# A change to a kernel

A Trainium2 kernel in Tile for eight cores. Each change is traced through the code before it is run; then its result is given, and at the end why.

## The inputs

From the reference program:

~~~python
D_MODEL = 1024
BATCH = 1
SEQ = 1024
DEPTH = 1
GRID_W = 64
N_ATT_HEADS = 8
ATT_HEAD_DIM = 64
D_ATT = N_ATT_HEADS * ATT_HEAD_DIM
WIN_H_MAX = 8
WIN_W = 16
Q_BLOCK_W = 16
KV_BLOCK_W = Q_BLOCK_W + WIN_W
N_COL_BLOCKS = GRID_W // Q_BLOCK_W
D_REC = D_MODEL
N_REC_BLOCKS = 16
REC_BLOCK = D_REC // N_REC_BLOCKS
CONV_W = 4
LRU_C = 8.0
N_DIR = 2
D_FF = 4 * D_MODEL
EPS = 1e-6
D_IN = 3 * D_ATT + 2 * D_REC + 2 * D_MODEL
SPLITS = [int(v) for v in np.cumsum([D_ATT, D_ATT, D_ATT, D_REC, D_REC, D_MODEL])]
kernel_name = "hybrid_natten_rglru_gated_encoder"
_drawn_inputs = setup_float32
def setup_float32(seed: int = 0) -> dict:
    key = jax.random.key(0)
    ks = jax.random.split(key, 20)
    f32 = jnp.float32
    nrm = lambda k, shape, fan_in: jax.random.normal(k, shape, f32) * (fan_in ** -0.5)
    x = jax.random.normal(ks[0], (BATCH, SEQ, D_MODEL), f32)
    ln1_g = 1.0 + 0.05 * jax.random.normal(ks[1], (DEPTH, D_MODEL), f32)
    w_in = nrm(ks[2], (DEPTH, D_MODEL, D_IN), D_MODEL)
    b_in = 0.02 * jax.random.normal(ks[3], (DEPTH, D_IN), f32)
    rpb = 0.02 * jax.random.normal(ks[4], (DEPTH, N_ATT_HEADS, 2 * WIN_H_MAX - 1, 2 * WIN_W - 1), f32)
    w_att_o = nrm(ks[5], (DEPTH, D_ATT, D_MODEL), D_ATT)
    conv_w = nrm(ks[6], (DEPTH, CONV_W, D_REC), CONV_W)
    conv_b = 0.02 * jax.random.normal(ks[7], (DEPTH, D_REC), f32)
    w_rg_a = nrm(ks[8], (DEPTH, N_DIR, N_REC_BLOCKS, REC_BLOCK, REC_BLOCK), REC_BLOCK)
    b_rg_a = 0.02 * jax.random.normal(ks[9], (DEPTH, N_DIR, D_REC), f32)
    w_rg_i = nrm(ks[10], (DEPTH, N_DIR, N_REC_BLOCKS, REC_BLOCK, REC_BLOCK), REC_BLOCK)
    b_rg_i = 0.02 * jax.random.normal(ks[11], (DEPTH, N_DIR, D_REC), f32)
    a_c = jax.random.uniform(ks[12], (DEPTH, N_DIR, D_REC), f32, 0.9, 0.999)
    a0 = a_c ** (1.0 / LRU_C)
    lru_lambda = jnp.log(a0) - jnp.log1p(-a0)
    w_rec_o = nrm(ks[13], (DEPTH, D_REC, D_MODEL), D_REC)
    w_out = nrm(ks[14], (DEPTH, D_MODEL, D_MODEL), D_MODEL)
    ln2_g = 1.0 + 0.05 * jax.random.normal(ks[15], (DEPTH, D_MODEL), f32)
    w_ff1 = nrm(ks[16], (DEPTH, D_MODEL, D_FF), D_MODEL)
    w_ff2 = nrm(ks[17], (DEPTH, D_FF, D_MODEL), D_FF)
    lnf_g = 1.0 + 0.05 * jax.random.normal(ks[18], (D_MODEL,), f32)
    return {"x": x, "ln1_g": ln1_g, "w_in": w_in, "b_in": b_in, "rpb": rpb,
            "w_att_o": w_att_o, "conv_w": conv_w, "conv_b": conv_b,
            "w_rg_a": w_rg_a, "b_rg_a": b_rg_a, "w_rg_i": w_rg_i, "b_rg_i": b_rg_i,
            "lru_lambda": lru_lambda, "w_rec_o": w_rec_o, "w_out": w_out,
            "ln2_g": ln2_g, "w_ff1": w_ff1, "w_ff2": w_ff2, "lnf_g": lnf_g}
def setup_float32(seed=0):
    import zlib
    import numpy as np
    out = dict(_drawn_inputs(seed))
    spreads = {}
    factors = {'rpb': 37.053, 'b_rg_a': 34.065, 'b_rg_i': 25.203}
    for name, (base, spread) in spreads.items():
        noise = np.random.default_rng([zlib.crc32(name.encode()), seed]).standard_normal(out[name].shape)
        drawn = base * np.exp(spread * noise) if base else spread * noise
        out[name] = __import__('jax').numpy.asarray(drawn.astype(out[name].dtype))
    for name, factor in factors.items():
        out[name] = (out[name] * factor).astype(out[name].dtype)
    return out
def setup_inputs():
    return {k: jnp.asarray(v).astype(jnp.bfloat16) for k, v in setup_float32(0).items()}
~~~

## The kernel

This version passes the check below. Lines that stand in the diff are not repeated here, as marked.

~~~python
import concourse.bass as bass
from concourse import mybir
from concourse.masks import make_identity
from concourse.replica_groups import get_cc_xor_peer_info
BF = mybir.dt.bfloat16
F32 = mybir.dt.float32
AF = mybir.ActivationFunctionType
OP = mybir.AluOpType
AX = mybir.AxisListType
C8 = ("core_a", "core_b", "hbm")
EPS = 1e-6
NEG = -1e30
def input_shard_spec():
    return {
        "x": (None, C8, None),
        "rpb": (None, C8, None, None),
        "conv_w": (None, None, C8),
        "conv_b": (None, C8),
        "w_rg_a": (None, None, C8, None, None),
        "b_rg_a": (None, None, C8),
        "w_rg_i": (None, None, C8, None, None),
        "b_rg_i": (None, None, C8),
        "lru_lambda": (None, None, C8),
        "w_ff1": (None, None, "hbm"),
        "w_ff2": (None, "hbm", None),
    }
def kernel(tc, ins, outs):
    nc = tc.nc
    G = [list(range(8))]
    V, S, T, P = nc.vector, nc.scalar, nc.tensor, nc.gpsimd
    import contextlib
    es = contextlib.ExitStack()
    with es:
        es.enter_context(tc.manual_schedule())
        wp = es.enter_context(tc.sbuf_pool(name="wp", bufs=1))
        wm = es.enter_context(tc.sbuf_pool(name="wm", bufs=1))
        keep = es.enter_context(tc.sbuf_pool(name="keep", bufs=1))
        psum = es.enter_context(tc.psum_pool(name="psum", bufs=4))
        dram = es.enter_context(tc.tile_pool(name="dram", bufs=1, space=bass.MemoryType.DRAM))
        ph1 = tc.sbuf_pool(name="ph1", bufs=1)
        p1 = ph1.__enter__()
        def bank(name):
            return psum.tile([128, 512], F32, tag="bank", name=name)
        def scbank(name):
            return psum.tile([128, 512], F32, tag="sc", bufs=4, name=name)
        def after(inst, other):
# ... lines 47 to 53 stand in the diff
        xs = keep.tile([128, 1024], BF, name="xs")
        ident = keep.tile([128, 128], BF, name="ident")
        ident2 = keep.tile([128, 128], BF, name="ident2")
        cols = keep.tile([128, 48], F32, name="cols")
        halfc = keep.tile([128, 48], F32, name="halfc")
        ssq = keep.tile([128, 8], F32, name="ssq")
        epst = keep.tile([128, 1], F32, name="epst")
        quart = keep.tile([128, 1], F32, name="quart")
        bq8 = keep.tile([128, 1], F32, name="bq8")
        sp = keep.tile([128, 4, 2], F32, name="sp")
        n4 = keep.tile([128, 2], F32, name="n4")
        sm = keep.tile([128, 8, 4], F32, name="sm")
        fin = keep.tile([128, 8], F32, name="fin")
        pair = keep.tile([128, 128], F32, name="pair")
        rows1 = p1.tile([8, 128], BF, name="rows1")
        rows = p1.tile([48, 128], BF, name="rows")
        diagr = p1.tile([128, 128], BF, name="diagr")
        junk = p1.tile([128, 1024], BF, name="junk")
        zero = p1.tile([128, 512], BF, name="zero")
# ... lines 73 to 82 stand in the diff
        qT = p1.tile([64, 1024], BF, name="qT")
        kT = p1.tile([64, 1024], BF, name="kT")
# ... lines 85 to 91 stand in the diff
        wu = p1.tile([128, 1024], F32, name="wu")
        uc = p1.tile([128, 1024], BF, name="uc")
        gy = p1.tile([128, 1024], BF, name="gy")
        rec = p1.tile([128, 1024], BF, name="rec")
        wi = [p1.tile([128, 8, 128], BF, name=f"wi{s}") for s in range(4)]
        hT = [p1.tile([128, 8, 256], BF, name=f"hT{j}") for j in range(4)]
        gt = [junk, p1.tile([128, 1024], BF, name="gt1")]
        watt = wm.tile([128, 4, 1024], BF, name="watt", offset=0)
        wrec = wm.tile([128, 8, 1024], BF, name="wrec", offset=8192)
        wout = wm.tile([128, 8, 1024], BF, name="wout", offset=24576)
        w1 = [wp.tile([128, 8, 512], BF, name=f"w1_{m}") for m in range(4)]
        tb = dram.tile([4, 16, 15, 32], BF, name="tb")
        neg = rec[0:64, 0:480]
        V.memset(neg, NEG)
        V.memset(epst[:], EPS)
        V.memset(rows[:], 0.0)
        V.memset(zero[:], 0.0)
        V.memset(quart[:], 0.25)
        V.memset(upad[:, 0:2], 0.0)
        V.memset(upad[:, 1026:1028], 0.0)
        nc.scalar.dma_start(out=xs[:], in_=ins["x"][0])
        nc.scalar.dma_start(out=rows1[:], in_=ins["ln1_g"][0].rearrange("(a c) -> a c", c=128))
        pid = nc.sync.partition_id()
        make_identity(nc, ident[:])
        S.activation(fin[:, 0:1], epst[:], AF.Sqrt)
        w_in = ins["w_in"][0].rearrange("(k p) c -> p k c", p=128)
        w_big = w_in[:, :, 1536:5632].rearrange("p k (s c) -> p k s c", s=4)
        w_qkv = w_in[:, :, 0:1536].rearrange("p k (s c) -> p k s c", s=3)
        b_in = ins["b_in"]
        bqkv = b_in[:, 0:1536].rearrange("o (s c) -> o s c", s=3)
        nc.sync.dma_start(out=wi[0][:], in_=w_big[:, :, 0, bass.ds(pid * 128, 128)])
# ... lines 123 to 129 stand in the diff
        nc.gpsimd.dma_start(out=rows[24:32, :], in_=ins["ln2_g"][0].rearrange("(a c) -> a c", c=128))
        nc.gpsimd.dma_start(out=rows[5:9, :], in_=ins["conv_w"][0])
        nc.gpsimd.dma_start(out=rows[9:10, :], in_=ins["conv_b"][:])
        nc.gpsimd.dma_start(out=rows[10:12, :], in_=ins["b_rg_a"][0])
        nc.gpsimd.dma_start(out=rows[12:14, :], in_=ins["b_rg_i"][0])
        tap = tb[:]
        rp = ins["rpb"][0, 0]
        def tbap(off, dims):
            return bass.AP(tensor=tap.tensor, offset=tap.offset + off, ap=dims)
        def rpap(off, dims):
            return bass.AP(tensor=rp.tensor, offset=rp.offset + off, ap=dims)
        CS, NS = 480, 7680
        for n in (1, 2):
            nc.sync.dma_start(out=tbap(n * NS, [[CS + 1, 16], [32, 15], [1, 16]]),
                              in_=rpap(7, [[0, 16], [31, 15], [1, 16]]))
        nc.sync.dma_start(out=tbap(0, [[32, 15], [CS, 8], [1, 16]]),
                          in_=rpap(15, [[31, 15], [-1, 8], [1, 16]]))
        nc.sync.dma_start(out=tbap(8 * CS, [[CS + 1, 8], [32, 15], [1, 16]]),
                          in_=rpap(7, [[0, 8], [31, 15], [1, 16]]))
        nc.sync.dma_start(out=tbap(3 * NS + 8, [[CS + 1, 8], [32, 15], [1, 16]]),
# ... lines 150 to 156 stand in the diff
        V.scalar_tensor_tensor(hown[:, 4:8, :].rearrange("p a b -> p (a b)"), xs[:, 512:1024], 1.0, xs[:, 512:1024],
# ... lines 158 to 164 stand in the diff
        V.tensor_copy(cols[:, 16:24], pst1[:])
        ccm = tc.collective(
            replica_groups=G, sems=8,
# ... lines 168 to 174 stand in the diff
                            cols[:, 16 + 2 * j:18 + 2 * j].unsqueeze(2).broadcast_to([128, 2, 128]), OP.mult)
            inc = cc.remote_dma_broadcast_einops(
                hT[j][:], hown[:, 2 * j:2 * j + 2, :].rearrange("p k f -> p (k f)"),
                remote_sem=cc.sems[j], repeat="R p f -> S p R f")
        gathered = cc.last_trigger
        P.memset(wg[:], 0.0)
        for b in range(2):
            for gi, nm in enumerate(("w_rg_a", "w_rg_i")):
                nc.gpsimd.dma_start(
                    out=wg[b * 64:(b + 1) * 64, 2 * gi:2 * gi + 2, b * 64:(b + 1) * 64],
                    in_=ins[nm][0][:, b].rearrange("d c e -> c d e"),
                )
        V.memset(bias_[0][:], NEG)
        V.memset(bias_[1][:], NEG)
        def bload(h):
            for rl in range(8):
# ... lines 191 to 201 stand in the diff
        V.tensor_scalar(halfc[:, 0:16], cols[:, 0:16], 0.5, None, OP.mult)
        V.tensor_scalar(bq8[:], cols[:, 0:1], 0.125, None, OP.mult)
        lam = cols[:, 14:16]
        V.tensor_scalar(sp[:, 0], lam, -1.0, 0.0, OP.mult, OP.max)
        V.scalar_tensor_tensor(sp[:, 1], lam, -1.0, lam, OP.mult, OP.min)
        for j in range(4):
            V.tensor_scalar(diag[:, j, :], ident[:], cols[:, 5 + j:6 + j], None, OP.mult)
        S.activation(sp[:, 1], sp[:, 1], AF.Exp)
        S.activation(sp[:, 2], sp[:, 1], AF.Ln, bias=1.0)
# ... lines 211 to 229 stand in the diff
            return T.matmul(ps[:].rearrange("p (a b) -> p a b", a=4), w,
                            hT[j][:, 4 * n:4 * n + 4, kk * 128:(kk + 1) * 128],
                            start=(j == 0 and kk == 0), stop=(j == 3 and kk == 1))
        Ms = [lambda k: wi[0][:, k, :], lambda k: wqk[:, k].rearrange("p s c -> p (s c)")]
        zps = [[bank(f"z{m}{n}") for n in range(2)] for m in range(2)]
        for j in range(4):
            for m in range(2):
                for n in range(2):
                    for kk in range(2):
                        zmm(zps[m][n], Ms[m](2 * j + kk), j, n, kk)
        stream = []
        def ld(out, in_, extra=None):
            d = nc.sync.dma_start(out=out, in_=in_)
            if len(stream) >= 4:
                after(d, stream[-4])
            if extra is not None:
                after(d, extra)
            stream.append(d)
# ... lines 248 to 254 stand in the diff
                ld(t[:, k], v[:, k])
        v1 = ins["w_ff1"][0].rearrange("(k p) c -> p k c", p=128)
        for m in range(4):
            for kq in range(4):
                ld(w1[m][:, 2 * kq:2 * kq + 2], v1[:, 2 * kq:2 * kq + 2, m * 512:(m + 1) * 512])
        for n in range(2):
            V.tensor_scalar(upad[:, 2 + n * 512:2 + (n + 1) * 512], zps[0][n][:], cols[:, 1:2], None, OP.add)
        for n in range(2):
            sl = slice(n * 512, (n + 1) * 512)
            S.activation(qT[:, sl].rearrange("p (m r c) -> p r m c", m=4, r=8)[:, ::-1],
                         zps[1][n][0:64, :].rearrange("p (r m c) -> p r m c", r=8, m=4), AF.Identity, bias=bq8[0:64], scale=0.125)
            S.activation(kT[:, sl], zps[1][n][64:128, :], AF.Identity, bias=cols[64:128, 0:1])
        for n in range(2):
            cb = bank(f"cv{n}")
# ... lines 269 to 281 stand in the diff
            h, n = divmod(i, 4)
            sc[i] = scbank(f"sc{i}")
            c0 = cstart[n]
# ... lines 285 to 290 stand in the diff
        def norm(i):
# ... lines 292 to 317 stand in the diff
                zmm(ps, w[:, k, :], k // 2, n, k % 2)
            return ps
        def square(d):
# ... lines 321 to 421 stand in the diff
        cc.wait_inc(cc.sems[5], i5, acquire=[attR[:]])
        ccm.__exit__(None, None, None)
        ph1.__exit__(None, None, None)
        p2 = es.enter_context(tc.sbuf_pool(name="p2", bufs=1, reuse_waits="tile"))
        w2 = [p2.tile([128, 4, 1024], BF, name=f"w2_{g}") for g in range(4)]
        lnf = p2.tile([128, 512], BF, name="lnf")
        attK = p2.tile([128, 4, 128], BF, name="attK")
        mix = p2.tile([128, 8, 128], BF, name="mix")
        t1 = [p2.tile([128, 256], F32, name=f"t1{g}") for g in range(4)]
        t2 = [p2.tile([128, 256], F32, name=f"t2{g}") for g in range(2)]
        x2 = p2.tile([128, 2, 512], F32, name="x2")
        x2b = p2.tile([128, 2, 512], BF, name="x2b")
        x2T = p2.tile([128, 8, 128], BF, name="x2T")
        junk2 = p2.tile([128, 512], BF, name="junk2")
        act = p2.tile([128, 16, 128], BF, name="act")
        actp = p2.tile([128, 16, 128], BF, name="actp")
        x2Tp = p2.tile([128, 8, 128], BF, name="x2Tp")
        pps = p2.tile([128, 2, 512], BF, name="pps")
        ppr = p2.tile([128, 2, 512], BF, name="ppr")
        allo = p2.tile([128, 2, 8, 512], BF, name="allo")
        y = [p2.tile([128, 512], F32, name=f"y{h}") for h in range(2)]
        yl = [p2.tile([128, 512], F32, name=f"yl{h}") for h in range(2)]
        ob = [p2.tile([128, 512], BF, name=f"ob{h}") for h in range(2)]
        c2m = tc.collective(replica_groups=G, shared_outs=[allo[:], x2Tp[:], ppr[:]], sems=5)
        c2 = c2m.__enter__()
        def swap(dst, src, sem):
            for arm in tc.SwitchCoreId([mybir.EngineType.Pool], n=128):
                peer = get_cc_xor_peer_info(arm.logical, 1, node_id_4=arm.node_id_4)
                back = get_cc_xor_peer_info(arm.logical ^ 1, 1, node_id_4=arm.node_id_4)
                c2.remote_dma(dst, src, remote_sem=sem, pid=peer.peer_pid,
                              routing_id=peer.peer_routing_id, dma_engine_mask=peer.peer_dma_mask)
                c2.wait_inc(sem, bin(back.peer_dma_mask).count("1"), acquire=[dst])
        rls = [p2.tile([128, 512], BF, name=f"rl{i}") for i in range(2)]
        v2 = ins["w_ff2"][0].rearrange("(k p) c -> p k c", p=128)
        for g in range(4):
            for k in range(4):
# ... lines 458 to 464 stand in the diff
                T.matmul(ps[n * 64:(n + 1) * 64, :], lhsT[:, h * 64:(h + 1) * 64], rhs[:, n * 512:(n + 1) * 512],
                         start=start, stop=stop, tile_position=(0, n * 64))
        for h in range(2):
            halves(po[h], ident2[:], xs[:], h, True, False)
        for g in range(4):
            yr = bank(f"yr{g}")
            for m in (2 * g, 2 * g + 1):
                for k in range(8):
                    T.matmul(yr[:, (m % 2) * 128:(m % 2 + 1) * 128], wrec[:, k, m * 128:(m + 1) * 128], recR[:, k, :],
                             start=(k == 0), stop=(k == 7))
# ... lines 475 to 482 stand in the diff
                for k in range(4):
                    T.matmul(ya[:, (m % 2) * 128:(m % 2 + 1) * 128], watt[:, k, m * 128:(m + 1) * 128], attK[:, k, :],
                             start=(k == 0), stop=(k == 3))
            V.scalar_tensor_tensor(t2[g % 2][:], gaR[:, 2 * g:2 * g + 2].rearrange("p a b -> p (a b)"), 1.0,
                                   ya[:, 0:256], OP.add, OP.mult)
            V.tensor_tensor(mix[:, 2 * g:2 * g + 2].rearrange("p a b -> p (a b)"), t1[g][:], t2[g % 2][:], OP.add)
        for ks in (range(0, 6), range(6, 8)):
            for h in range(2):
                for k in ks:
                    halves(po[h], mix[:, k, :], wout[:, k, :], h, False, k == 7)
        x2Tv = x2T[:].rearrange("p (n c) (h t) -> p c n h t", n=2, h=2)
        lnv = cols[:, 24:32].rearrange("p (n c) -> p c n", n=2)
        for cp in range(2):
            for h in range(2):
                S.activation(x2b[:, h, cp * 256:(cp + 1) * 256], po[h][:, cp * 256:(cp + 1) * 256], AF.Copy, scale=0.5)
                px = psum.tile([128, 2, 128], BF, tag="sc", bufs=4, name=f"px{cp}{h}")
                for t in range(2):
                    T.transpose(px[:, t, :], x2b[:, h, (2 * cp + t) * 128:(2 * cp + t + 1) * 128], ident[:])
                V.tensor_tensor(x2Tv[:, 2 * cp:2 * cp + 2, :, h, :], px[:].rearrange("p c (n t) -> p c n t", n=2),
                                lnv[:, 2 * cp:2 * cp + 2].unsqueeze(3).broadcast_to([128, 2, 2, 64]), OP.mult)
        swap(x2Tp[:], x2T[:], c2.sems[2])
        for h in range(2):
            V.tensor_scalar(x2[:, h], po[h][:], 0.5, None, OP.mult)
            S.activation(junk2[:], x2[:, h], AF.Square, accum_out=ssq[:, 3 + h:4 + h])
        korder = (0, 1, 4, 5, 2, 3, 6, 7)
        for who, (xt, at) in enumerate(((x2T, act), (x2Tp, actp))):
            for mg in range(4):
                fb = bank(f"f{who}{mg}")
                for mi in range(4):
                    for k in korder:
                        T.matmul(fb[:, mi * 128:(mi + 1) * 128], w1[mg][:, k, mi * 128:(mi + 1) * 128], xt[:, k, :],
                                 start=(k == korder[0]), stop=(k == korder[-1]))
                rl_ = rls[mg % 2]
                S.activation(rl_[:], fb[:], AF.Relu)
                V.tensor_tensor(at[:, 4 * mg:4 * mg + 4].rearrange("p a b -> p (a b)"), rl_[:], rl_[:], OP.mult)
                if who == 0 and mg == 1:
                    psq = scbank("psq")
                    T.matmul(psq[:, 0:2], pair[:], ssq[:, 3:5], start=True, stop=True)
                    V.tensor_scalar(fin[:, 4:6], psq[:, 0:2], 1.0 / 1024, EPS, OP.mult, OP.add)
                    V.reciprocal(fin[:, 6:8], fin[:, 4:6])
        for h in range(2):
            pp = bank(f"pp{h}")
            for k in range(16):
                halves(pp, actp[:, k, :], w2[k // 4][:, k % 4, :], h, k == 0, k == 15)
            S.copy(pps[:, h], pp[:])
            swap(ppr[:, h], pps[:, h], c2.sems[3 + h])
        def finish(h):
            psf = scbank(f"psf{h}")
            T.matmul(psf[:, 0:1], pair[:], ssq[:, 6 + h:7 + h], start=True, stop=True)
            S.activation(fin[:, h:h + 1], psf[:, 0:1], AF.Sqrt, scale=1.0 / 1024, bias=epst[:])
            V.reciprocal(fin[:, 2 + h:3 + h], fin[:, h:h + 1])
            S.activation(ob[h][:, 0:192], yl[h][:, 0:192], AF.Copy, scale=fin[:, 2 + h:3 + h])
            V.tensor_scalar(ob[h][:, 192:512], yl[h][:, 192:512], fin[:, 2 + h:3 + h], None, OP.mult)
            for arm in tc.SwitchCoreId([mybir.EngineType.Pool], n=128):
                r = arm.logical % 8
                if r == 0:
                    total = 0
                    for q in range(1, 8):
                        peer = get_cc_xor_peer_info(arm.logical + q, q, node_id_4=arm.node_id_4)
                        total += bin(peer.peer_dma_mask).count("1")
                    c2.wait_inc(c2.sems[h], total, acquire=[allo[:, h]])
                else:
                    peer = get_cc_xor_peer_info(arm.logical, r, node_id_4=arm.node_id_4)
                    c2.remote_dma(allo[:, h, r], ob[h][:], remote_sem=c2.sems[h], pid=peer.peer_pid,
                                  routing_id=peer.peer_routing_id, dma_engine_mask=peer.peer_dma_mask)
            orow = outs[0][0].rearrange("(r h t) (n c) -> h n t r c", r=8, h=2, n=2)[h]
            with tc.If(pid == 0):
                for n in range(2):
                    nc.sync.dma_start(out=orow[n][:, 0], in_=ob[h][n * 64:(n + 1) * 64, :])
                for n in range(2):
                    nc.sync.dma_start(out=orow[n][:, 1:8], in_=allo[n * 64:(n + 1) * 64, h, 1:8])
        S.activation(fin[:, 0:1], epst[:], AF.Sqrt)
        for h in range(2):
            pf = bank(f"pf{h}")
            V.scalar_tensor_tensor(x2[:, h], ppr[:, h], fin[:, 6 + h:7 + h], x2[:, h], OP.mult, OP.add)
            for k in range(16):
                halves(pf, act[:, k, :], w2[k // 4][:, k % 4, :], h, k == 0, k == 15)
                if h == 1 and k == 9:
                    finish(0)
            V.scalar_tensor_tensor(y[h][:], pf[:], fin[:, 6 + h:7 + h], x2[:, h], OP.mult, OP.add)
            S.activation(junk2[:], y[h][:], AF.Square, accum_out=ssq[:, 6 + h:7 + h])
            V.tensor_tensor(yl[h][:], y[h][:], lnf[:], OP.mult)
        finish(1)
        c2m.__exit__(None, None, None)
~~~

## The check

Each version is built for the chip and then run in the instruction-level simulator with its race detector on. The run must end, and the outputs must be finite and agree with the reference within bounds. A version can fail by a data race, a semaphore race, a deadlock, NaN or inf, wrong values, a read of memory that it has not written, or a refusal by the build. The simulator fills memory that was never written with NaN and refuses most reads of bytes that still belong to an earlier tile. Tile gives a tile its slot at its first write; tiles of one tag take their slots in the order in which the code first writes them, while other ready work may be reordered; a deadlock over slots is found when the kernel is built. The race detector takes semaphore waits and drains, with what follows from them, as order. Queue order serves between TensorE's matmuls and transposes, except in the row-tile case below; on another engine it does not order a compute instruction's write after an earlier compute instruction's read, whatever the distance. It also counts as data races, when nothing orders them, two engines on one PSUM bank and 32-partition quadrant, reads included; two matmuls from different row tiles of one tiling mode into one bank and quadrant; and two Pool instructions in which different Q7 cores both read or both write the same 16 partitions, the cores being counted from each operand's start partition. A wait on an engine's compute instruction covers its earlier compute instructions. Most reads of SBUF or PSUM bytes last written under another tensor's name are refused, padding included.

## Change 1, to the kernel above

~~~diff
--- before.py
+++ after.py
@@ -47,7 +47,7 @@
             tc.add_manual_dep(inst.ins, other.ins.name,
                               mybir.DependencyInfo(mybir.DependencyClass.Sync, mybir.DependencyReason.DATA),
                               reason="weight load pacing")
-        attR = keep.tile([64, 8, 128], BF, name="attR")
+        attR = keep.tile([128, 8, 64], BF, name="attR")
         recR = keep.tile([128, 8, 128], BF, name="recR")
         gaR = keep.tile([128, 8, 128], BF, name="gaR")
         grR = keep.tile([128, 8, 128], BF, name="grR")
@@ -73,10 +73,10 @@
         hown = p1.tile([128, 8, 128], BF, name="hown")
         diag = p1.tile([128, 4, 128], BF, name="diag")
         wg = p1.tile([128, 4, 128], BF, name="wg")
-        sel = p1.tile([128, 4, 2, 128], BF, name="sel")
         wqk = p1.tile([128, 8, 2, 64], BF, name="wqk")
         wv = p1.tile([128, 8, 64], BF, name="wv")
-        vnat = p1.tile([128, 8, 64], BF, name="vnat")
+        vTs = p1.tile([128, 4, 8, 32], BF, name="vTs")
+        wp2 = p1.tile([128, 1024], F32, name="wp2")
         upad = p1.tile([128, 1028], BF, name="upad")
         bias_ = [p1.tile([128, 1552], BF, name=f"bias{h}") for h in range(2)]
         bias = [b[:, 0:1536].rearrange("p (n k) -> p n k", n=4) for b in bias_]
@@ -85,7 +85,7 @@
         vsb = p1.tile([128, 4, 4, 64], BF, name="vsb")
         prs = [p1.tile([128, 384], BF, name=f"pr{i}") for i in range(4)] + [bias_[0][:, i * 384:(i + 1) * 384] for i in range(4)]
         pTs = [p1.tile([128, 3, 128], BF, name=f"pT{i}") for i in range(4)]
-        attT = p1.tile([64, 1024], BF, name="attT")
+        attT = p1.tile([128, 512], BF, name="attT")
         ta = [p1.tile([128, 1024], F32, name=f"ta{d}") for d in range(2)]
         ti = [p1.tile([128, 1024], BF, name=f"ti{d}") for d in range(2)]
         a2 = [p1.tile([128, 1024], F32, name=f"a2{d}") for d in range(2)]
@@ -123,7 +123,8 @@
         nc.gpsimd.dma_start(out=tb[:].rearrange("n c d k -> (n c) (d k)"), in_=neg)
         nc.sync.dma_start(out=rows[1:5, :], in_=b_in[0, 1536:5632].rearrange("(s c) -> s c", s=4)[:, bass.ds(pid * 128, 128)])
         nc.sync.dma_start(out=rows[0:1, :].rearrange("o (s c) -> o s c", s=2), in_=bqkv[:, 0:2, bass.ds(pid * 64, 64)])
-        nc.sync.dma_start(out=rows[32:33, 0:64], in_=bqkv[:, 2, bass.ds(pid * 64, 64)])
+        nc.sync.dma_start(out=rows[32:33, :].rearrange("o (s c) -> o s c", s=2),
+                          in_=bqkv[:, 2, bass.ds(pid * 64, 64)].unsqueeze(1).broadcast_to([1, 2, 64]))
         for s in range(2):
             nc.sync.dma_start(out=wqk[:, :, s, :], in_=w_qkv[:, :, s, bass.ds(pid * 64, 64)])
         nc.gpsimd.dma_start(out=rows[14:16, :], in_=ins["lru_lambda"][0])
@@ -150,7 +151,7 @@
                           in_=rpap(7, [[0, 8], [31, 15], [1, 16]]))
         nc.sync.dma_start(out=tbap(8 * CS + 3 * NS + 16, [[32, 15], [CS, 8], [1, 16]]),
                           in_=rpap(7, [[31, 15], [-1, 8], [1, 16]]))
-        wb = bank("warm")
+        wb = scbank("warm")
         for _ in range(9):
             T.matmul(wb[:], zero[:, 0:128], zero[:], start=True, stop=True)
         S.activation(junk[:, 0:512], xs[:, 0:512], AF.Square, accum_out=ssq[:, 0:1])
@@ -158,7 +159,7 @@
                                OP.mult, OP.mult, accum_out=ssq[:, 7:8])
         V.tensor_tensor(ssq[:, 0:1], ssq[:, 0:1], ssq[:, 7:8], OP.add)
         S.activation(ssq[:, 1:2], ssq[:, 0:1], AF.Sqrt, scale=1.0 / 1024, bias=epst[:])
-        pst1 = psum.tile([128, 8], BF, tag="bank", name="pst1")
+        pst1 = psum.tile([128, 8], BF, tag="sc", bufs=4, name="pst1")
         T.transpose(pst1[:], rows1[:], ident[0:8, 0:8])
         V.reciprocal(ssq[:, 2:3], ssq[:, 1:2])
         V.tensor_scalar(diagr[:], ident[:], ssq[:, 2:3], None, OP.mult)
@@ -168,7 +169,7 @@
             shared_outs=[t[:] for t in hT] + [attR[:], recR[:], gaR[:], grR[:]])
         cc = ccm.__enter__()
         for j in range(4):
-            ph = psum.tile([128, 2, 128], F32, tag="bank", name=f"ph{j}")
+            ph = psum.tile([128, 2, 128], F32, tag="sc", bufs=4, name=f"ph{j}")
             for kk in range(2):
                 T.matmul(ph[:, kk, :], xs[:, (2 * j + kk) * 128:(2 * j + kk + 1) * 128], diagr[:], start=True, stop=True)
             V.tensor_tensor(hown[:, 2 * j:2 * j + 2, :], ph[:],
@@ -191,11 +192,12 @@
                 R = 8 * h + rl
                 rs = min(max(R - 4, 0), 8)
                 k0, d0 = rs - 4 * h, rs - R + 7
-                nc.gpsimd.dma_start(
+                bl = (nc.scalar if h == 0 and rl % 2 else nc.gpsimd).dma_start(
                     out=bias[h][(7 - rl) * 16:(8 - rl) * 16, :, k0 * 32:(k0 + 8) * 32],
                     in_=tap[:, :, d0:d0 + 8, :].rearrange("n c d k -> c n (d k)"),
                 )
-        pst = psum.tile([128, 48], BF, tag="bank", name="pst")
+            return bl
+        pst = psum.tile([128, 48], BF, tag="sc", bufs=4, name="pst")
         T.transpose(pst[:], rows[:], ident[0:48, 0:48])
         V.tensor_copy(cols[:, 0:16], pst[:, 0:16])
         V.tensor_copy(cols[:, 24:48], pst[:, 24:48])
@@ -211,19 +213,14 @@
         V.tensor_tensor(sp[:, 3], sp[:, 0], sp[:, 2], OP.add)
         V.tensor_scalar(n4[:], sp[:, 3], -4.0, None, OP.mult)
         S.activation(fin[:, 1:2], epst[:], AF.Tanh)
-        wb2 = bank("warm2")
+        wb2 = scbank("warm2")
         for _ in range(8):
             T.matmul(wb2[:], zero[:, 0:128], zero[:], start=True, stop=True)
-        bload(0)
-        P.memset(sel[:], 0.0)
-        for n, c0 in enumerate((0, 8, 24, 32)):
-            for par in range(2):
-                P.tensor_copy(sel[:, n, par, par * 64:(par + 1) * 64].rearrange("p (r c) -> p r c", r=2),
-                              ident[:].rearrange("p (r c) -> p r c", r=2)[:, :, c0:c0 + 32])
+        bias0 = bload(0)
+        bload(1)
         P.tensor_scalar(ident2[:], ident[:], 2.0, None, OP.mult)
         for q in range(2):
             P.tensor_tensor(pair[:, q * 64:(q + 1) * 64], ident[:, 0:64], ident[:, 64:128], OP.add)
-        bload(1)
         for j in range(4):
             cc.wait_inc(cc.sems[j], inc, acquire=[hT[j][:]])
         def zmm(ps, w, j, n, kk):
@@ -248,7 +245,7 @@
             return d
         ld(wv[:], w_qkv[:, :, 2, bass.ds(pid * 64, 64)], gathered)
         for s in range(1, 4):
-            ld(wi[s][:], w_big[:, :, s, bass.ds(pid * 128, 128)])
+            ld(wi[s][:], w_big[:, :, s, bass.ds(pid * 128, 128)], bias0 if s == 1 else None)
         for t, nm, kt in ((watt, "w_att_o", 4), (wrec, "w_rec_o", 8), (wout, "w_out", 8)):
             v = ins[nm][0].rearrange("(k p) c -> p k c", p=128)
             for k in range(kt):
@@ -269,13 +266,14 @@
             for j in range(4):
                 T.matmul(cb[:], diag[:, j, :], upad[:, n * 512 + j:n * 512 + j + 512], start=(j == 0), stop=(j == 3))
             V.tensor_scalar(uc[:, n * 512:(n + 1) * 512], cb[:], cols[:, 9:10], None, OP.add)
-        vb = scbank("vb")
-        def vproj(r0):
-            for R in range(r0, r0 + 4):
-                for k in range(8):
-                    j, kk = divmod(k, 2)
-                    T.matmul(vb[:, R * 64:(R + 1) * 64], hT[j][:, R, kk * 128:(kk + 1) * 128], wv[:, k, :],
-                             start=(k == 0), stop=(k == 7))
+        vps = scbank("vT")
+        def vproj(ks):
+            for k in ks:
+                j, kk = divmod(k, 2)
+                for n in range(2):
+                    T.matmul(vps[n * 64:(n + 1) * 64, :].rearrange("p (a b) -> p a b", a=4), wv[:, k, :],
+                             hT[j][:, 4 * n:4 * n + 4, kk * 128:(kk + 1) * 128],
+                             start=(k == 0), stop=(k == 7), tile_position=(0, n * 64))
         cstart = [0, 8, 24, 32]
         sc = {}
         def scores(i):
@@ -285,6 +283,7 @@
             T.matmul(sc[i][:, 0:384], ident[:], bias[h][:, n, :], start=True, stop=False)
             kv = kT[:].rearrange("p (r c) -> p r c", c=64)[:, 4 * h:4 * h + 12, c0:c0 + 32]
             T.matmul(sc[i][:, 0:384].rearrange("p (a b) -> p a b", b=32), qT[:, i * 128:(i + 1) * 128], kv, start=False, stop=True)
+        def rmax(i):
             V.tensor_reduce(sm[:, i, 0:1], sc[i][:, 0:384], AX.X, OP.max, negate=True)
         def expo(i):
             S.activation(prs[i][:], sc[i][:, 0:384], AF.Exp, bias=sm[:, i, 0:1], accum_out=sm[:, i, 1:2])
@@ -292,26 +291,30 @@
             V.reciprocal(sm[:, i, 2:3], sm[:, i, 1:2])
             V.tensor_scalar(prs[i][:], prs[i][:], sm[:, i, 2:3], None, OP.mult)
         avs = {}
-        def pv(i):
-            h, n = divmod(i, 4)
-            if n == 0:
-                avs[h] = bank(f"av{h}")
+        def pv(i0):
+            h, n0 = divmod(i0, 4)
+            if n0 == 0:
+                avs[h] = scbank(f"av{h}")
             for t in range(3):
-                T.matmul(avs[h][0:64, n * 128:(n + 1) * 128], vsb[:, h + t, n, :], pTs[i % 4][:, t, :],
-                         start=(t == 0), stop=(t == 2))
+                for n in (n0, n0 + 1):
+                    T.matmul(avs[h][(n % 2) * 64:(n % 2 + 1) * 64, (n // 2) * 128:(n // 2 + 1) * 128],
+                             vsb[:, h + t, n, :], pTs[n][:, t, :],
+                             start=(t == 0), stop=(t == 2), tile_position=(0, (n % 2) * 64))
         def attout(h):
             S.activation(
-                attT[:, h * 512:(h + 1) * 512].rearrange("p (r n c) -> p n r c", r=8, n=4)[:, :, ::-1],
-                avs[h][0:64, :].rearrange("p (n r c) -> p n r c", n=4, r=8), AF.Identity, bias=cols[0:64, 32:33])
-        def gates(d):
-            for dst, gi in ((ta[d], 0), (ti[d], 1)):
-                for n in range(2):
-                    sl = slice(n * 512, (n + 1) * 512)
-                    gp = bank(f"g{gi}{d}{n}")
-                    T.matmul(gp[:], wg[:, 2 * gi + d, :], uc[:, sl], start=True, stop=True)
-                    S.activation(dst[:, sl], gp[:], AF.Tanh, bias=halfc[:, 10 + 2 * gi + d:11 + 2 * gi + d], scale=0.5)
-            P.tensor_tensor(wu[:], ti[d][:], uc[:], OP.mult)
-            P.tensor_tensor(ti[d][:], wu[:], uc[:], OP.add)
+                attT[:, h * 256:(h + 1) * 256].rearrange("p (r n c) -> p n r c", r=8, n=2)[:, :, ::-1],
+                avs[h][:, 0:256].rearrange("p (n r c) -> p n r c", n=2, r=8), AF.Identity, bias=cols[:, 32:33])
+        gps = {}
+        def gmm(gi, d, n):
+            gp = gps[gi, d, n] = bank(f"g{gi}{d}{n}")
+            T.matmul(gp[:], wg[:, 2 * gi + d, :], uc[:, n * 512:(n + 1) * 512], start=True, stop=True)
+        def gact(gi, d):
+            for n in range(2):
+                S.activation((ta, ti)[gi][d][:, n * 512:(n + 1) * 512], gps[gi, d, n][:], AF.Tanh,
+                             bias=halfc[:, 10 + 2 * gi + d:11 + 2 * gi + d], scale=0.5)
+        def gated(d):
+            P.tensor_tensor(wp2[:], ti[d][:], uc[:], OP.mult)
+            P.tensor_tensor(ti[d][:], wp2[:], uc[:], OP.add)
         def zhalf(w, n, name):
             ps = bank(name)
             for k in range(8):
@@ -321,101 +324,126 @@
             V.tensor_scalar(ta[d][:], ta[d][:], 1.0, None, OP.min)
             V.tensor_tensor(a2[d][:], ta[d][:], ta[d][:], OP.mult)
         hdir = [rec, ti[1]]
-        def recur(d):
+        def rmul(d):
             V.tensor_tensor(wu[:], ti[d][:], a2[d][:], OP.mult)
+        def rscan(d):
             if d == 0:
                 V.tensor_tensor_scan(hdir[d][:], ta[d][:], wu[:], 0.0, OP.mult, OP.add)
             else:
                 V.tensor_tensor_scan(hdir[d][:, ::-1], ta[d][:, ::-1], wu[:, ::-1], 0.0, OP.mult, OP.add)
         def ptr(i):
-            ptp[i] = psum.tile([128, 3, 128], BF, tag="bank", name=f"ptp{i}")
+            ptp[i] = psum.tile([128, 3, 128], BF, tag="sc", bufs=4, name=f"ptp{i}")
             for t in range(3):
                 T.transpose(ptp[i][:, t, :], prs[i][:, t * 128:(t + 1) * 128], ident[:])
         def ptc(i):
-            if i < 4:
+            if i % 2 == 0:
                 V.tensor_copy(pTs[i % 4][:], ptp[i][:])
             else:
                 S.copy(pTs[i % 4][:], ptp[i][:])
         ptp = {}
         def decay(d):
             S.activation(ta[d][:], ta[d][:], AF.Exp, bias=n4[:, d:d + 1], scale=n4[:, d:d + 1])
-        vproj(0)
+        def sqrtm(d):
+            S.activation(a2[d][:], a2[d][:], AF.Sqrt, bias=quart[:], scale=-0.25)
+        def gate_out(w, g, ps, col):
+            for n in range(2):
+                S.activation(g[:, n * 512:(n + 1) * 512], ps[n][:], AF.Tanh, bias=halfc[:, col:col + 1], scale=0.5)
+        vproj(range(0, 3))
+        gmm(0, 0, 0)
+        vproj(range(3, 4))
+        gmm(0, 0, 1)
+        gmm(1, 0, 0)
+        gmm(1, 0, 1)
+        gact(0, 0)
+        decay(0)
+        gact(1, 0)
+        gated(0)
+        vproj(range(4, 8))
+        vv = vps[:].rearrange("p (r c) -> p r c", c=64)
+        V.tensor_copy(vTs[:, 0::3].rearrange("p n r c -> p r n c"), vv.rearrange("p r (n c) -> p r n c", n=2))
+        for n in (1, 2):
+            V.tensor_copy(vTs[:, n], vv[:, :, cstart[n]:cstart[n] + 32])
+        for gi in range(2):
+            for n in range(2):
+                gmm(gi, 1, n)
+        gact(0, 1)
+        decay(1)
+        gact(1, 1)
+        gated(1)
+        square(0)
         scores(0)
+        scores(1)
+        rmax(0)
+        rmax(1)
+        vtp = psum.tile([128, 4, 4, 64], BF, tag="sc", bufs=4, name="vtp")
+        for gl in range(2):
+            for n in range(4):
+                for b in range(2):
+                    T.transpose(vtp[:, 2 * b + gl, n, :],
+                                vTs[b * 64:(b + 1) * 64, n, gl * 4:gl * 4 + 4, :].rearrange("p r c -> p (r c)"),
+                                ident[b * 64:(b + 1) * 64, b * 64:(b + 1) * 64])
+        V.tensor_copy(vsb[:], vtp[:])
         expo(0)
-        gates(0)
-        decay(0)
-        vproj(4)
-        V.tensor_copy(vnat[:].rearrange("p r d -> p (r d)"), vb[:])
-        scores(1)
         expo(1)
-        norm(0)
-        for n2 in range(2):
-            vk = bank(f"vk{n2}")
-            for nn in range(2):
-                n = 2 * n2 + nn
-                for par in range(2):
-                    T.matmul(vk[:, nn * 256:(nn + 1) * 256].rearrange("p (g d) -> p g d", g=4), sel[:, n, par, :],
-                             vnat[:].rearrange("p (g t) d -> p g t d", t=2)[:, :, par, :],
-                             start=(par == 0), stop=(par == 1))
-            V.tensor_copy(vsb[:, :, 2 * n2:2 * n2 + 2, :].rearrange("p g n d -> p n g d"),
-                          vk[:].rearrange("p (n g d) -> p n g d", n=2, g=4))
-        gates(1)
-        decay(1)
+        square(1)
         scores(2)
         scores(3)
-        square(0)
+        rmax(2)
+        rmax(3)
+        norm(0)
         norm(1)
         expo(2)
         expo(3)
-        yps = [zhalf(wi[1], 0, "zy0")]
-        square(1)
+        yps = [zhalf(wi[1], n, f"zy{n}") for n in range(2)]
+        norm(2)
+        norm(3)
+        sqrtm(0)
+        rmul(0)
+        sqrtm(1)
+        rscan(0)
+        for n in range(2):
+            S.activation(gy[:, n * 512:(n + 1) * 512], yps[n][:], AF.Gelu_apprx_tanh, bias=cols[:, 2:3])
+        gap = [zhalf(wi[2], n, f"zga{n}") for n in range(2)]
+        gate_out(wi[2], gt[0], gap, 3)
         scores(4)
         scores(5)
-        for d in range(2):
-            S.activation(a2[d][:], a2[d][:], AF.Sqrt, bias=quart[:], scale=-0.25)
-        yps.append(zhalf(wi[1], 1, "zy1"))
-        recur(0)
-        for n in range(2):
-            S.activation(gy[:, n * 512:(n + 1) * 512], yps[n][:], AF.Gelu_apprx_tanh, bias=cols[:, 2:3])
-        gps = [zhalf(wi[2], 0, "zga0"), zhalf(wi[2], 1, "zga1")]
+        rmax(4)
+        rmax(5)
+        rmul(1)
         scores(6)
-        norm(2)
         scores(7)
-        norm(3)
-        for n in range(2):
-            S.activation(gt[0][:, n * 512:(n + 1) * 512], gps[n][:], AF.Tanh, bias=halfc[:, 3:4], scale=0.5)
-        recur(1)
+        rmax(6)
+        rmax(7)
         for i in range(4, 8):
             expo(i)
-        gps = [zhalf(wi[3], 0, "zgr0"), zhalf(wi[3], 1, "zgr1")]
-        for n in range(2):
-            S.activation(gt[1][:, n * 512:(n + 1) * 512], gps[n][:], AF.Tanh, bias=halfc[:, 4:5], scale=0.5)
-        V.tensor_tensor(rec[:], rec[:], ti[1][:], OP.add)
-        V.tensor_tensor(rec[:], rec[:], gy[:], OP.mult)
         for i in range(4):
             ptr(i)
             ptc(i)
-        norm(4)
-        norm(5)
-        for i in range(4):
+        rscan(1)
+        grp = [zhalf(wi[3], 0, "zgr0")]
+        for i in (0, 2):
             pv(i)
         attout(0)
+        grp.append(zhalf(wi[3], 1, "zgr1"))
+        V.tensor_tensor(rec[:], rec[:], ti[1][:], OP.add)
+        V.tensor_tensor(rec[:], rec[:], gy[:], OP.mult)
+        for i in range(4, 8):
+            norm(i)
         for i in range(4, 8):
             ptr(i)
             ptc(i)
-            if i < 6:
-                norm(i + 2)
-        for i in range(4, 8):
+        for i in (4, 6):
             pv(i)
         attout(1)
+        gate_out(wi[3], gt[1], grp, 4)
         def a2a(dst, src, sem):
             return cc.remote_dma_broadcast_einops(
                 dst[:], src[:].rearrange("p (s f) -> p s f", s=8), remote_sem=cc.sems[sem],
                 rearrange="R p S f -> S p R f")
         i6 = a2a(gaR, gt[0], 6)
         i4 = a2a(recR, rec, 4)
+        i5 = a2a(attR, attT, 5)
         i7 = a2a(grR, gt[1], 7)
-        i5 = a2a(attR, attT, 5)
         cc.wait_inc(cc.sems[4], i4, acquire=[recR[:]])
         cc.wait_inc(cc.sems[6], i6, acquire=[gaR[:]])
         cc.wait_inc(cc.sems[7], i7, acquire=[grR[:]])
@@ -458,7 +486,8 @@
                 ld(w2[g][:, k], v2[:, 4 * g + k])
         for n in range(2):
             ld(lnf[n * 64:(n + 1) * 64], ins["lnf_g"][n * 512:(n + 1) * 512].unsqueeze(0).broadcast_to([64, 512]))
-        ar = attR[:].rearrange("p (a b) f -> p a b f", b=2)
+        ar = attR[:].rearrange("p (k b) f -> p k b f", b=2)
+        kr = attK[:].rearrange("p k (x n c) -> p k x n c", x=4, n=2)
         po = [bank(f"po{h}") for h in range(2)]
         def halves(ps, lhsT, rhs, h, start, stop):
             for n in range(2):
@@ -475,8 +504,10 @@
             V.scalar_tensor_tensor(t1[g][:], grR[:, 2 * g:2 * g + 2].rearrange("p a b -> p (a b)"), 1.0,
                                    yr[:, 0:256], OP.add, OP.mult)
             if g == 1:
-                V.tensor_copy(attK[0:64], ar[:, :, 0, :])
-                V.tensor_copy(attK[64:128], ar[:, :, 1, :])
+                for hp in range(2):
+                    for n in range(2):
+                        V.tensor_copy(kr[hp * 64:(hp + 1) * 64, :, :, n, :],
+                                      ar[n * 64:(n + 1) * 64, :, hp, :].rearrange("p k (x c) -> p k x c", c=16))
         for g in range(4):
             ya = scbank(f"ya{g}")
             for m in (2 * g, 2 * g + 1):
~~~

### Trace

**Step 1. Hunks in order.**
- `attR` goes from [64,8,128] to [128,8,64], half the bytes per partition.
- `sel` and `vnat` leave; `vTs` [128,4,8,32] BF and `wp2` [128,1024] F32 arrive; `attT` becomes [128,512].
- `rows[32:33]` gets the V bias twice, in 128 columns.
- `wb`, `pst1`, `ph{j}`, `pst`, `wb2` move from tag "bank" to tag "sc" (4 slots).
- `bload` splits its DMAs for h=0 between the ACT and Pool queues and returns the last; `bias0` paces `wi[1]`.
- `vproj` writes a transposed V into `vps`, two column tiles.
- `rmax` is split from `scores`; `pv` works on pairs with column tiles; `attout` packs into 128 partitions.
- `gates` splits into `gmm`, `gact`, `gated`; `recur` into `rmul`, `rscan`.
- The main sequence is reordered, and a new block of transposes fills `vtp`.
- The `a2a` for `attT` moves ahead of the one for `grR`.
- `attK` is filled by four copies.

**Step 2. Space.** In the phase pool `sel` frees 2048 bytes per partition, `vnat` 1024 and `attT` 1024; `vTs` adds 2048 and `wp2` 4096, so +2048. `attR` gives back 1024 in `keep`. Net growth is 1 KiB.

**Step 3. Bias row.** `bqkv[:, 2, bass.ds(pid * 64, 64)].unsqueeze(1).broadcast_to([1, 2, 64])` is [1,2,64], as is `rows[32:33, :]` split with s=2. After the transpose of `rows`, `cols[:, 32]` holds b_v[p mod 64] on all partitions. `attout` reads `cols[:, 32:33]`, written by `V.tensor_copy(cols[:, 24:48], pst[:, 24:48])`. Those bytes have a writer.

**Step 4. `vproj`.** For k=0, n=0 the output is `vps[0:64]`, 4×128 = 512 columns, one bank; n=1 goes to partitions 64–127. Both contract 128 rows, so the row tile is 0 and the column tiles are 0 and 64. Does `start=True` for n=1 clear the bits of n=0? The Trainium skill's PSUM page limits the clear to the quadrants written: quadrants 2 and 3 against 0 and 1. The groups run k=0..7 undisturbed; the `gmm` matmuls in between go to tag "bank". `tile_position=(0, n * 64)` matches each output's start partition.

**Step 5. `vTs`.** `vv` is [128,8,64]. `vTs[:, 0::3]` names n=0 and 3, filled from columns 0:32 and 32:64; n=1 and 2 come from `cstart` 8 and 24. All four n are written before any transpose reads them. VectorE has one PSUM input and a BF output in SBUF, which is legal.

**Step 6. The `vtp` block.** `vtp` is [128,4,4,64] BF: 16·64·2 = 2048 bytes per partition, exactly one bank. The innermost loop is `for b in range(2)`.
- gl=0, n=0, b=0: input `vTs[0:64, 0, 0:4, :]`, [64,128]; identity at partitions 0:64; output `vtp[:, 0, 0, :]`, [128,64], all four quadrants, bytes 0–127.
- gl=0, n=0, b=1: input `vTs[64:128, ...]`, identity `ident[64:128, 64:128]`; output `vtp[:, 2, 0, :]`, all four quadrants of the same bank, bytes 1024–1151.
- Middle, gl=0, n=2: b=0 and b=1 again, at groups 0 and 2.
- Last, gl=1, n=3, b=1: output `vtp[:, 3, 3, :]`, same bank.

The layout is sound: group 2b+gl covers rows 8b+4gl to +3, which `vsb[:, h + t, n, :]` expects. Is the order sound? A contraction of 64 partitions from 0 sits in row tile 0; one from 64 sits in row tile 64, because the TensorE page of the Trainium skill derives the row position from the operands' start partition. These are two row tiles of one 64-row mode, alternating over sixteen transposes, and all write one bank across all quadrants. The same skill's PSUM page says that two TensorE writes from different row tiles into one bank and quadrant collide, and that software must synchronise them. Between b=0 and b=1 the code has only the next `T.transpose`; no wait, no other engine and no separate PSUM tile. The check accepts queue order between TensorE instructions except in this case. Disjoint byte ranges do not help, since the rule goes by bank and quadrant. This is a data race met at the second transpose.

**Step 7. Do other new matmuls mix row tiles?** `pv` contracts 128 keys from partition 0, with column tiles 0 and 64, so it has one row tile. Each pair's groups lie in different quadrants, and the pair for n0=2 starts at columns 128–255 only after t=2 of the first pair, so its clear hits a finished group. `scores` takes `qT` and `kT` from partition 0.

**Step 8. Slots of tag "sc".** First writes run warm, pst1, ph0–3, pst, warm2, vT, sc0, sc1, vtp, sc2, sc3, sc4–7, ptp0–3, av0, ptp4–7, av1. vT is last read by the `vTs` copies, before sc2; sc0 by `expo(0)`, before sc3; sc1 and vtp also before sc4. sc4–7 are consumed by `expo(4..7)` before ptp0. av0 is first written after `ptc(0)`, and `attout(0)` precedes ptp4. No slot waits on later code.

**Step 9. Slots of tag "bank".** z00, z01, z10, z11 are evacuated into `upad`, `qT`, `kT`; cv0 and cv1 into `uc`. The four g banks of d=0 are read by `gact(0, 0)` and `gact(1, 0)` before those of d=1 are written. zy, zga and zgr each have their ACT reader before slots run out. This closes too.

**Step 10. Buffers reused in the new order.** `prs[4..7]` overlie `bias_[0]`, read last by `scores(3)`, ahead of `expo(4)`, and Tile tracks that write after read. `wu` is read by `rscan(0)` before `rmul(1)` rewrites it. `pTs[0]` is rewritten by `ptc(4)` after `pv(0)`. `wp2` is written by Pool before it is read, every operand starting at partition 0, so each core keeps its own 16 partitions.

**Step 11. Attention exchange.** `attT` holds h·256 + r·32 + (n//2)·16 + c, with n%2 as the partition half. A slice of 64 is two grid rows, so x = 2·row + n//2 and token x·32 + (n%2)·16 + c matches `kr`. `attR` is acquired under `sems[5]` with `i5`, whatever the order of the sends.

**Step 12. Weighing.** The values and slots trace clean. What remains is step 6: row tiles 0 and 64 writing one bank in all quadrants, ordered by the queue alone, present on every schedule. No earlier build refusal shows in the printed lines. The forecast is a data race reported in the `vtp` transposes.

Verdict before the run: it fails with a data race (chance of passing: 7 in 100).

### Result

The version failed with a data race.

~~~text
concourse.bass_interp.WorkerRaceCondition: Worker process crashed during simulation: 1 (exit code 1), 2 (exit code 1), 3 (exit code 1), 4 (exit code 1), 5 (exit code 1), 6 (exit code 1), 7 (exit code 1), 8 (exit code 1)
Worker 1 raised bass_rust.PsumBankConflict: PSUM bank conflict (core 0): PE WRITE(vtp_472) and the earlier PE WRITE(vtp_472) both use PSUM bank 2, partitions 0-31, and nothing orders them: the earlier instruction is PE instruction #192 and engine PE is only synchronized with PE instructions through #174. PSUM collision: two Tensor Engine matmuls from different row tiles (stationary operands at SBUF partitions 0 and 64, tiling mode 64x128) write the same PSUM bank quadrant (partitions 0-127 and 0-127) without ordering. The PE array runs different row tiles of one tiling mode concurrently; on tr [cut]
Prior Instruction I-473 :  PE Matmult out=[dt.bfloat16@vtp_472_set:[[1024, 128], [1, 64]]] in=[dt.bfloat16@ident_118_set:[[128, 64], [1, 64]], dt.bfloat16@vTs_141_set:[[1024, 64], [1, 128]]] start_tensor_calc=True stop_tensor_calc=True is_transpose=True tile_size=(64, 128) tile_position=(0, 0) ldweights=False  layer=timed_kernel
Current Instruction I-474 :  PE Matmult out=[dt.bfloat16@vtp_472_set+512:[[1024, 128], [1, 64]]] in=[dt.bfloat16@ident_118_set+8256:[[128, 64], [1, 64]], dt.bfloat16@vTs_141_set+65536:[[1024, 64], [1, 128]]] start_tensor_calc=True stop_tensor_calc=True is_transpose=True tile_size=(64, 128) tile_position=(64, 0) ldweights=False  layer=timed_kernel
Prior Instruction Traceback:
File "kernel.py", line 382, in kernel
T.transpose(vtp[:, 2 * b + gl, n, :],
Current Instruction Traceback:
File "kernel.py", line 
~~~

## Why change 1 failed

Another version passed the same check. Against the failing version:

~~~diff
--- before.py
+++ after.py
@@ -375,14 +375,15 @@
         scores(1)
         rmax(0)
         rmax(1)
-        vtp = psum.tile([128, 4, 4, 64], BF, tag="sc", bufs=4, name="vtp")
+        vtp = [psum.tile([128, 2, 4, 64], BF, tag="sc", bufs=4, name=f"vtp{b}") for b in range(2)]
         for gl in range(2):
             for n in range(4):
                 for b in range(2):
-                    T.transpose(vtp[:, 2 * b + gl, n, :],
+                    T.transpose(vtp[b][:, gl, n, :],
                                 vTs[b * 64:(b + 1) * 64, n, gl * 4:gl * 4 + 4, :].rearrange("p r c -> p (r c)"),
                                 ident[b * 64:(b + 1) * 64, b * 64:(b + 1) * 64])
-        V.tensor_copy(vsb[:], vtp[:])
+        for b in range(2):
+            V.tensor_copy(vsb[:, 2 * b:2 * b + 2], vtp[b][:])
         expo(0)
         expo(1)
         square(1)
~~~

The fault lies in the new transposes. `vtp` is [128, 4, 4, 64] BF, 4·4·64·2 = 2048 bytes per partition, exactly one PSUM bank. With `for b in range(2)` innermost, `vTs[b * 64:(b + 1) * 64, ...]` and the matching `ident` block start at partition 0 and then at 64, so consecutive transposes sit in row tiles (0, 0) and (64, 0) of one tiling mode, 64x128.

I-473 writes `vtp[:, 0, 0, :]` on all 128 partitions. I-474 writes `vtp[:, 2, 0, :]`, at element 512 of the same bank, on the same partitions. The message counts the earlier one as PE instruction #192 and PE as synchronized only through #174. The deciding rule, in the check, the message and the PSUM page alike, is that queue order does not cover two row tiles of one tiling mode writing one bank and quadrant. Disjoint columns do not help.

In the repair, `vtp = [psum.tile([128, 2, 4, 64], ...) for b in range(2)]` and `vtp[b][:, gl, n, :]` give each row tile its own bank, and the two copies read them apart. That is a cure: the colliding pair no longer shares a bank, and within one bank only one row tile writes.

The hazard is real on the chip. The PSUM page measures such pairs of matmuls as error 1004 at 4 or more fp32 columns, and each transpose here fills 32 words per partition; it gives no separate figure for transposes. This kernel on a chip: not run.

The trace in hindsight. The forecast was right. Step 6 decided it: it found row tiles 0 and 64, the full 2048-byte bank and the collision at "the second transpose", which is the printed pair I-473 and I-474, with the offset of 1024 bytes matching `+512` BF elements. The passing version keeps the V layout, the `pv` column tiles, the reused buffers and the exchange of steps 3 to 5, 7, 10 and 11, so those doubts are settled for the check. Step 8's slot order is confirmed only with one more "sc" tile in the sequence. Step 2 gave only the net growth; the repaired build settles the SBUF space.

To carry over. When a change splits matmuls or transposes over operands that start at SBUF partitions 0 and 64, work out the row tile of each and check that two row tiles of one tiling mode never write the same PSUM bank and quadrant without a wait or an explicit drain between them; different columns of one tile are not enough.
